# A change to a kernel

A Trainium2 kernel in Tile for eight cores. Each change is traced through the code before it is run; then its result is given, and at the end why.

## The inputs

From the reference program:

~~~python
D_MODEL = 2048
BATCH = 1
SEQ = 512
DEPTH = 1
MEM_LEN = 256
NORM_EPS = 1e-6
DA_HEADS = 8
DA_QK_DIM = 64
DA_V_DIM = 2 * DA_QK_DIM
DA_WIDTH = DA_HEADS * DA_V_DIM
Q_BLOCK = 128
HG_HEADS = 8
HG_DK = 128
HG_DV = 128
HG_WIDTH = HG_HEADS * HG_DV
HG_CHUNK = 64
MIX_WIDTH = DA_WIDTH + HG_WIDTH
DA_Q_COLS = DA_HEADS * 2 * DA_QK_DIM
DA_K_COLS = DA_HEADS * 2 * DA_QK_DIM
DA_V_COLS = DA_WIDTH
HG_KEY_COLS = HG_HEADS * HG_DK
HG_VAL_COLS = HG_HEADS * HG_DV
IN_SIZES = (DA_Q_COLS, DA_K_COLS, DA_V_COLS, HG_KEY_COLS, HG_KEY_COLS, HG_VAL_COLS, HG_VAL_COLS)
IN_COLS = sum(IN_SIZES)
IN_SPLITS = tuple(int(v) for v in np.cumsum(IN_SIZES)[:-1])
REL_BUCKETS = 32
REL_MAX_DIST = 128
CX_HEADS = 4
CX_HEAD_DIM = 128
CX_WIDTH = CX_HEADS * CX_HEAD_DIM
FFN_HIDDEN = ((8 * D_MODEL // 3 + 255) // 256) * 256
kernel_name = "hymba_style_diffattn_hgrn2_hybrid"
~~~

The reference program's inputs, by name, type and shape, before any split over the cores:

~~~text
x: bfloat16 [1, 512, 2048]
mem: bfloat16 [1, 256, 2048]
w_in: bfloat16 [1, 2048, 7168]
w_out: bfloat16 [1, 2048, 2048]
w_cq: bfloat16 [1, 2048, 512]
w_ckv: bfloat16 [1, 2048, 1024]
w_co: bfloat16 [1, 512, 2048]
w_ffn_in: bfloat16 [1, 2048, 11264]
w_ffn_out: bfloat16 [1, 5632, 2048]
mix_pre_g: bfloat16 [1, 2048]
mix_post_g: bfloat16 [1, 2048]
cross_pre_g: bfloat16 [1, 2048]
cross_post_g: bfloat16 [1, 2048]
mem_norm_g: bfloat16 [1, 2048]
ffn_pre_g: bfloat16 [1, 2048]
ffn_post_g: bfloat16 [1, 2048]
da_subln_g: bfloat16 [1, 128]
hg_onorm_g: bfloat16 [1, 128]
lambda_q1: bfloat16 [1, 64]
lambda_k1: bfloat16 [1, 64]
lambda_q2: bfloat16 [1, 64]
lambda_k2: bfloat16 [1, 64]
hg_lb_logits: bfloat16 [1, 1024]
rel_bias: bfloat16 [32, 8]
~~~

## The kernel

This version passes the check below.

~~~python
import numpy as np
import ml_dtypes
from concourse import mybir
import concourse.bass as bass
BF = mybir.dt.bfloat16
F32 = mybir.dt.float32
H16 = mybir.dt.float16
I16 = mybir.dt.int16
A = mybir.AluOpType
F = mybir.ActivationFunctionType
AX = mybir.AxisListType
G8 = [list(range(8))]
ALL = ("core_a", "core_b", "hbm")
NEG = -1.0e30
EPS = 1e-6
SLOT = {3: 0, 4: 1, 0: 2, 1: 3, 2: 4, 5: 5, 6: 6}
BANKS = {"pa": 4, "pm": 2, "pf": 2}
LEVELS = (64, 32, 16, 8, 4, 2, 1)
def input_shard_spec():
    return {
        "w_ckv": (None, None, ALL),
        "w_ffn_out": (None, ALL, None),
    }
def _bucket(d):
    if d < 16:
        return d
    v = 16 + int(np.float32(np.log(np.float32(d) / np.float32(16))) / np.float32(np.log(128 / 16)) * np.float32(16))
    return min(v, 31)
def _consts():
    p = np.arange(128)
    ident = np.eye(128, dtype=np.float32)
    anti = ident[::-1].copy()
    sel = np.zeros((2, 128, 32), np.float32)
    for tl in range(2):
        for q in range(128):
            sel[tl, q, 16 * tl + q % 16] = 1.0
    bfc = np.concatenate([ident, anti, sel[0], sel[1]], axis=1).astype(ml_dtypes.bfloat16)
    hfc = np.concatenate([ident, sel[0], sel[1]], axis=1).astype(np.float16)
    msum = (p[:, None] % 32 == p[None, :] % 32).astype(np.float32) / 2048.0
    msum2 = (p[:, None] % 64 == p[None, :] % 64).astype(np.float32) / 2048.0
    msum16 = (p[:, None] % 16 == p[None, :] % 16).astype(np.float32) / 2048.0
    f32c = np.concatenate([msum2, msum, msum16], axis=1)
    blob = np.concatenate([hfc.view(np.int16), bfc.view(np.int16), f32c.view(np.int16)], axis=1)
    onehot = np.zeros((33, 640), np.float32)
    for y in range(640):
        d = 511 - y
        if d >= 0:
            onehot[_bucket(d), y] = 8.0
        else:
            onehot[32, y] = 1.0
    onehot = onehot.astype(ml_dtypes.bfloat16)
    masks = np.zeros((128, 8, 128), np.int16)
    s = p[:, None]
    t = p[None, :]
    for li, b in enumerate(LEVELS):
        same = (s // (2 * b)) == (t // (2 * b))
        masks[:, li, :] = same & ((s // b) % 2 == 0) & ((t // b) % 2 == 1)
    masks[:, 7, :] = s == t
    return blob, onehot, masks
def kernel(tc, ins, outs):
    nc = tc.nc
    x = ins["x"][0]
    mem = ins["mem"][0]
    w_in = ins["w_in"][0]
    w_out = ins["w_out"][0]
    w_cq = ins["w_cq"][0]
    w_ckv = ins["w_ckv"][0]
    w_co = ins["w_co"][0]
    w_fi = ins["w_ffn_in"][0]
    w_fo = ins["w_ffn_out"][0]
    out = outs[0][0]
    blob, onehot, masks = _consts()
    d_blob = nc.inline_tensor(blob, name="c_blob")
    d_oh = nc.inline_tensor(onehot, name="c_oh")
    d_mask = nc.inline_tensor(masks, name="c_mask")
    d_v = nc.dram_tensor("bias_v", [8, 640], BF)
    d_x2 = nc.dram_tensor("x2_rows", [128, 512], F32)
    pid = nc.sync.partition_id()
    pidg = nc.gpsimd.partition_id()
    with (
        tc.sbuf_pool(name="cst", bufs=1) as cst,
        tc.sbuf_pool(name="wts", bufs=1) as wts,
        tc.sbuf_pool(name="ra", bufs=1) as ra,
        tc.sbuf_pool(name="rb", bufs=1) as rbp,
        tc.sbuf_pool(name="rx", bufs=1) as rx,
        tc.sbuf_pool(name="rw", bufs=1) as rw,
        tc.sbuf_pool(name="rh", bufs=1) as rh,
        tc.sbuf_pool(name="ry", bufs=1) as ry,
        tc.sbuf_pool(name="rz", bufs=1) as rz,
        tc.sbuf_pool(name="act", bufs=1) as act,
        tc.sbuf_pool(name="rot", bufs=2) as rot,
        tc.psum_pool(name="psum", bufs=1) as psp,
        tc.manual_schedule(engines={mybir.EngineType.SP}),
    ):
        def ps(shape, dt=F32, tag="pa"):
            return psp.tile(shape, dt, name=tag, tag=tag, bufs=BANKS[tag])
        nc.scalar.preload_act_table_set("natural_log_exp_and_others")
        epst = cst.tile([128, 1], F32, name="epst")
        nc.vector.memset(epst[:], EPS)
        qz = rh.tile([128, 7, 512], H16, name="qz", offset=0)
        kz = rh.tile([128, 7, 512], H16, name="kz", offset=7168)
        at_in = act.tile([128, 4, 128], H16, name="at_in")
        nc.vector.memset(qz[:], 0.0)
        nc.vector.memset(kz[:], 0.0)
        nc.vector.memset(at_in[:], 0.0)
        xo = rw.tile([128, 1024], BF, name="xo", offset=0)
        xsrc = x[bass.ds(pid * 64, 64), :]
        nc.sync.dma_start(out=xo[:], in_=bass.AP(xsrc.tensor, xsrc.offset, [[1024, 2], [2048, 64], [1, 1024]]))
        mo = rw.tile([128, 512], BF, name="mo", offset=2048)
        msrc = mem[bass.ds(pid * 32, 32), :]
        gmix = cst.tile([16, 128], BF, name="gmix")
        nc.scalar.dma_start(out=gmix[:], in_=ins["mix_pre_g"][0].rearrange("(k p) -> k p", p=128))
        cb = cst.tile([128, 1280], I16, name="cb")
        nc.scalar.dma_start(out=cb[:], in_=d_blob[:])
        chf = cb[:, 0:192].bitcast(H16)
        cbf = cb[:, 192:512].bitcast(BF)
        cf = cb[:, 512:1280].bitcast(F32)
        msum2, msum, msum16 = cf[:, 0:128], cf[:, 128:256], cf[:, 256:384]
        gm4 = cst.tile([4, 512], BF, name="gm4")
        nc.gpsimd.dma_start(out=gm4[:], in_=ins["mem_norm_g"][0].rearrange("(c n) -> c n", c=4))
        g48 = cst.tile([32, 128], BF, name="g48")
        for n, nm in enumerate(("cross_pre_g", "ffn_pre_g")):
            nc.gpsimd.dma_start(out=g48[16 * n : 16 * n + 16, :], in_=ins[nm][0].rearrange("(k p) -> k p", p=128))
        oh = cst.tile([33, 640], BF, name="oh")
        nc.gpsimd.dma_start(out=oh[:], in_=d_oh[:])
        rb = cst.tile([33, 8], BF, name="rb")
        nc.vector.memset(rb[32:33, :], NEG)
        nc.gpsimd.dma_start(out=rb[0:32, :], in_=ins["rel_bias"][:, :])
        lamv = cst.tile([128, 4, 64], BF, name="lamv")
        for n, nm in enumerate(("lambda_q1", "lambda_k1", "lambda_q2", "lambda_k2")):
            nc.gpsimd.dma_start(out=lamv[:, n, :], in_=ins[nm][0:1, :].broadcast_to([128, 64]))
        gv = cst.tile([128, 2, 128], BF, name="gv")
        nc.gpsimd.dma_start(out=gv[:, 0, :], in_=ins["da_subln_g"][0:1, :].broadcast_to([128, 128]))
        nc.gpsimd.dma_start(out=gv[:, 1, :], in_=ins["hg_onorm_g"][0:1, :].broadcast_to([128, 128]))
        ident = cbf[:, 0:128]
        anti = cbf[:, 128:256]
        sel = (cbf[:, 256:288], cbf[:, 288:320])
        ident16 = chf[:, 0:128]
        sel16 = (chf[:, 128:160], chf[:, 160:192])
        win = ra.tile([128, 16, 7, 128], BF, name="win", offset=0)
        wv = w_in.rearrange("(k p) (g c) -> p k g c", p=128, g=7)
        last_win = []
        def sync_dep(inst, on, cls="Sync"):
            tc.add_manual_dep(inst.ins, on.ins.name, mybir.DependencyInfo(getattr(mybir.DependencyClass, cls), mybir.DependencyReason.DATA), reason="order")
        chain = []
        def paced(inst, depth):
            if len(chain) >= depth:
                sync_dep(inst, chain[-depth])
            chain.append(inst)
        def load_win(gs):
            for k in range(0, 16, 4):
                for g in gs:
                    last_win[:] = last_win + [nc.sync.dma_start(out=win[:, k : k + 4, SLOT[g], :], in_=wv[:, k : k + 4, g, bass.ds(pid * 128, 128)])]
        load_win((3, 4))
        nc.sync.dma_start(out=mo[:], in_=bass.AP(msrc.tensor, msrc.offset, [[512, 4], [2048, 32], [1, 512]]))
        def sigmoid(dst, src):
            nc.scalar.activation(dst, src, F.Abs)
            nc.scalar.activation(dst, dst, F.Exp, scale=-1.0)
            nc.scalar.activation(dst, dst, F.Ln, bias=1.0)
            nc.vector.scalar_tensor_tensor(dst, src, 0.0, dst, A.min, A.subtract)
            nc.scalar.activation(dst, dst, F.Exp)
        def rsqrt_cols(dst, src, n, mul=1.0):
            nc.scalar.activation(dst, src, F.Ln, bias=epst[:], scale=mul)
            nc.scalar.activation(dst, dst, F.Exp, scale=-0.5)
        xst = cst.tile([128, 2], F32, name="xst")
        xjk = rw.tile([128, 1024], BF, name="xjk", offset=4096)
        nc.scalar.activation(xjk[:, 0:512], xo[:, 0:512], F.Square, accum_out=xst[:, 0:1])
        nc.vector.scalar_tensor_tensor(xjk[:, 512:1024], xo[:, 512:1024], 1.0, xo[:, 512:1024], A.mult, A.mult, accum_out=xst[:, 1:2])
        rps = ps([128, 1])
        for j in range(2):
            nc.tensor.matmul(rps[:], lhsT=msum2, rhs=xst[:, j : j + 1], start=j == 0, stop=j == 1)
        rx_ = cst.tile([128, 1], F32, name="rx_")
        rsqrt_cols(rx_[:], rps[:], 1)
        gT = cst.tile([128, 4, 16], F32, name="gT")
        gm_ps = ps([128, 16], BF)
        nc.tensor.transpose(gm_ps[:], gmix[:], ident[0:16, 0:16])
        nc.vector.tensor_copy(gT[:, 0, :], gm_ps[:])
        xh = xo[:].bitcast(H16)
        xsend = rw.tile([128, 8, 2, 64], H16, name="xsend", offset=6144)
        xT = [rbp.tile([128, 8, 512], H16, name=f"xT{q}", offset=8192 * q) for q in range(2)]
        for q in range(2):
            nc.vector.tensor_scalar(xh[:, 512 * q : 512 * q + 512], xo[:, 512 * q : 512 * q + 512], rx_[:], None, A.mult)
        for q in range(2):
            tp = ps([128, 4, 2, 64], H16)
            for kk in range(4):
                nc.tensor.transpose(tp[:, kk].rearrange("p c t -> p (c t)"), xh[:, 512 * q + 128 * kk : 512 * q + 128 * kk + 128], ident16)
            gap = gT[:, 0, :].rearrange("p (c k) -> p k c", c=2)[:, 4 * q : 4 * q + 4].unsqueeze(3).broadcast_to([128, 4, 2, 64])
            xready = nc.vector.tensor_mul(xsend[:, 4 * q : 4 * q + 4], tp[:], gap)
        with tc.collective(replica_groups=G8, stream="x", shared_outs=[xT[0][:], xT[1][:]], sems=2) as cc:
            incs = []
            for q in range(2):
                src = xsend[:, 4 * q : 4 * q + 4].rearrange("p k c t -> p (k c t)")
                incs.append(cc.remote_dma_broadcast_einops(xT[q][:], src, remote_sem=cc.sems[q], repeat="R p f -> S p R f"))
            for q in range(2):
                cc.wait_inc(cc.sems[q], incs[q], acquire=[xT[q][:]])
        gT_ps = ps([128, 48], BF)
        gm4v = gm4[:].rearrange("c (p k) -> c k p", k=4)
        for k in range(4):
            nc.tensor.transpose(gT_ps[:, 4 * k : 4 * k + 4], gm4v[:, k], ident[0:4, 0:4])
        nc.tensor.transpose(gT_ps[:, 16:48], g48[:], ident[0:32, 0:32])
        nc.vector.tensor_copy(gT[:, 1, :].rearrange("p (c k) -> p k c", c=4), gT_ps[:, 0:16].rearrange("p (k c) -> p k c", k=4))
        nc.vector.tensor_copy(gT[:, 2:4, :], gT_ps[:, 16:48].rearrange("p (a k) -> p a k", a=2))
        def xk(n):
            q, kk, c = n // 8, (n // 2) % 4, n % 2
            return 8 * c + 4 * q + kk, xT[q][:].rearrange("p R (k c t) -> p k c R t", k=4, c=2)[:, kk, c]
        load_win((0, 1))
        sync_dep(last_win[8], xready)
        vps = ps([8, 512])
        vps2 = ps([8, 128])
        nc.tensor.matmul(vps[:], lhsT=rb[:], rhs=oh[:, 0:512], start=True, stop=True)
        nc.tensor.matmul(vps2[:], lhsT=rb[:], rhs=oh[:, 512:640], start=True, stop=True)
        vsb = cst.tile([8, 640], BF, name="vsb")
        nc.vector.tensor_copy(vsb[:, 0:512], vps[:])
        nc.vector.tensor_copy(vsb[:, 512:640], vps2[:])
        nc.gpsimd.dma_start(out=d_v[:, :], in_=vsb[:])
        tr = cst.tile([128, 512], BF, name="tr")
        row = d_v[bass.ds(pidg, 1), 0:512]
        win_ap = bass.AP(row.tensor, row.offset, [[1, 128], [1, 512]])
        nc.gpsimd.dma_start(out=tr[:], in_=win_ap)
        load_win((2, 5, 6))
        mst = cst.tile([128, 1], F32, name="mst")
        nc.scalar.activation(xjk[:, 0:512], mo[:], F.Square, accum_out=mst[:])
        mps = ps([128, 1])
        nc.tensor.matmul(mps[:], lhsT=msum, rhs=mst[:], start=True, stop=True)
        rm_ = cst.tile([128, 1], F32, name="rm_")
        rsqrt_cols(rm_[:], mps[:], 1)
        mh = mo[:].bitcast(H16)
        nc.vector.tensor_scalar(mh, mo[:], rm_[:], None, A.mult)
        msend = rw.tile([128, 512], H16, name="msend", offset=8192)
        memT = rx.tile([128, 8, 512], H16, name="memT", offset=0)
        tp = ps([128, 4, 4, 32], H16, tag="pm")
        mhv = mh.rearrange("r (p k) -> r k p", k=4)
        for kk in range(4):
            nc.tensor.transpose(tp[:, kk].rearrange("p c t -> p (c t)"), mhv[:, kk], ident16)
        gap = gT[:, 1, :].rearrange("p (c k) -> p k c", c=4).unsqueeze(3).broadcast_to([128, 4, 4, 32])
        nc.vector.tensor_mul(msend[:].rearrange("p (k c t) -> p k c t", k=4, c=4), tp[:], gap)
        with tc.collective(replica_groups=G8, stream="m", shared_outs=[memT[:]], sems=1) as cc:
            inc = cc.remote_dma_broadcast_einops(memT[:], msend[:], remote_sem=cc.sems[0], repeat="R p f -> S p R f")
            mem_trigger = cc.last_trigger
            cc.wait_inc(cc.sems[0], inc, acquire=[memT[:]])
        mask = cst.tile([128, 8, 128], I16, name="mask")
        nc.sync.dma_start(out=mask[:], in_=d_mask[:])
        wckv = wts.tile([128, 16, 128], BF, name="wckv", offset=0)
        nc.sync.dma_start(out=wckv[:].rearrange("p (c k) n -> p c (k n)", c=4), in_=w_ckv.rearrange("(c p k) n -> p c (k n)", c=4, k=4))
        wo = rw.tile([128, 2, 2048], BF, name="wo", offset=16384)
        for b in range(2):
            nc.sync.dma_start(out=wo[:, b, :], in_=w_out[bass.ds(pid * 128 + 1024 * b, 128), :])
        wcq = rw.tile([128, 16, 512], BF, name="wcq", offset=0)
        for k in range(0, 16, 4):
            paced(nc.sync.dma_start(out=wcq[:, k : k + 4, :], in_=w_cq.rearrange("(k p) c -> p k c", p=128)[:, k : k + 4, :]), 3)
        xres = []
        for h in range(2):
            t = act.tile([128, 512], BF, name=f"xres{h}")
            row = x[bass.ds(pid * 16 + 256 * h, 1), :]
            for c in range(4):
                src = bass.AP(row.tensor, row.offset + 512 * c, [[128 * 2048, 2], [2048, 16], [1, 512]])
                nc.sync.dma_start(out=t[32 * c : 32 * c + 32, :], in_=src)
            xres.append(t)
        gpost = {}
        for nm in ("mix_post_g", "cross_post_g", "ffn_post_g"):
            t = cst.tile([128, 512], BF, name=nm)
            g = ins[nm][0:1, :]
            nc.sync.dma_start(out=t[:], in_=bass.AP(g.tensor, g.offset, [[512, 4], [0, 32], [1, 512]]))
            gpost[nm] = t
        qk_mm = {}
        def proj_T(g, R0=0, R1=8):
            p = ps([128, 8, 64], tag="pf")
            for n in range(16):
                k, xv = xk(n)
                mm = nc.tensor.matmul(p[:, R0:R1], lhsT=win[:, k, SLOT[g], :], rhs=xv[:, R0:R1], start=n == 0, stop=n == 15)
            qk_mm[R0 // 4] = mm
            return p[:, R0:R1].rearrange("p R t -> p (R t)")
        pf = proj_T(3)
        az = rh.tile([128, 512], F32, name="az", offset=16384)
        nc.scalar.activation(az[:], pf, F.Abs)
        nc.scalar.activation(az[:], az[:], F.Exp, scale=-1.0)
        nc.scalar.activation(az[:], az[:], F.Ln, bias=1.0)
        lf = rh.tile([128, 512], F32, name="lf", offset=18432)
        lf_op = nc.vector.scalar_tensor_tensor(lf[:], pf, 0.0, az[:], A.min, A.subtract)
        bc = rh.tile([128, 512], F32, name="bc", offset=20480)
        nc.vector.tensor_tensor_scan(bc[:], lf[:], lf[:], 0.0, A.add, A.bypass)
        nc.scalar.activation(az[:], lf[:], F.Exp)
        kh = rh.tile([128, 512], H16, name="kh", offset=22528)
        nc.vector.tensor_scalar(kh[:], az[:], -1.0, 1.0, A.mult, A.add)
        pq = proj_T(4)
        qh = rh.tile([128, 512], H16, name="qh", offset=23552)
        nc.scalar.activation(qh[:], pq, F.Copy)
        lsc = cst.tile([128, 2, 64], F32, name="lsc")
        lsum = cst.tile([128, 2], F32, name="lsum")
        for m in range(2):
            lam_op = nc.vector.scalar_tensor_tensor(lsc[:, m, :], lamv[:, 2 * m, :], 1.0, lamv[:, 2 * m + 1, :], A.mult, A.mult, accum_out=lsum[:, m : m + 1])
            sync_dep(lam_op, lf_op, "NoSync")
        lexp = cst.tile([128, 2], F32, name="lexp")
        nc.scalar.activation(lexp[:], lsum[:], F.Exp)
        nlam = cst.tile([128, 1], F32, name="nlam")
        nc.vector.tensor_sub(nlam[:], lexp[:, 1:2], lexp[:, 0:1])
        nc.vector.tensor_scalar(nlam[:], nlam[:], -0.2, None, A.add)
        gda = cst.tile([128, 128], F32, name="gda")
        lam_op = nc.vector.tensor_scalar(gda[:], gv[:, 0, :], 0.8, None, A.mult)
        ghg = cst.tile([128, 128], F32, name="ghg")
        sync_dep(lam_op, lf_op, "NoSync")
        lam_op = nc.vector.tensor_copy(ghg[:], gv[:, 1, :])
        sync_dep(lam_op, lf_op, "NoSync")
        qd = rh.tile([128, 512], H16, name="qd", offset=24576)
        kd = rh.tile([128, 512], H16, name="kd", offset=25600)
        def qk_half(h):
            for g, dst in ((0, qd), (1, kd)):
                p = proj_T(g, 4 * h, 4 * h + 4)
                nc.scalar.activation(dst[:, 256 * h : 256 * h + 256], p, F.Copy)
        vig = act.tile([128, 4, 384], H16, name="vig")
        sg = act.tile([128, 4, 128], F32, name="sg")
        def proj_tok(i):
            p = ps([128, 384], tag="pf")
            for n in range(16):
                k, xv = xk(n)
                for a in range(2):
                    nc.tensor.matmul(p[64 * a : 64 * a + 64, :], lhsT=xv[:, 2 * i + a], rhs=win[:, k, 4:7, :], start=n == 0, stop=n == 15, skip_group_check=True)
            nc.scalar.activation(vig[:, i, :], p[:], F.Copy)
        pool_ops = []
        def level_ops(b, lo, n, qdst, kdst):
            v = bc[:, lo : lo + 2 * b * n].rearrange("p (n b) -> p n b", b=2 * b)
            if b == 256:
                dd = rh.tile([128, 512], F32, name="ddx", offset=16384)
                ee = rh.tile([128, 512], F32, name="eex", offset=18432)
            else:
                dd = rot.tile([128, 256], F32, name="dd", bufs=2)
                ee = rot.tile([128, 256], F32, name="ee", bufs=2)
            dv = dd[:, 0 : 2 * b * n].rearrange("p (n b) -> p n b", b=2 * b)
            pool_ops.append(nc.gpsimd.tensor_sub(dv, v, v[:, :, b - 1 : b].broadcast_to([128, n, 2 * b])))
            ev = ee[:, 0 : 2 * b * n].rearrange("p (n b) -> p n b", b=2 * b)
            nc.scalar.activation(ev[:, :, 0:b], dv[:, :, 0:b], F.Exp, scale=-1.0)
            nc.scalar.activation(ev[:, :, b : 2 * b], dv[:, :, b : 2 * b], F.Exp)
            qv = qh[:, lo : lo + 2 * b * n].rearrange("p (n b) -> p n b", b=2 * b)
            kv = kh[:, lo : lo + 2 * b * n].rearrange("p (n b) -> p n b", b=2 * b)
            nc.vector.tensor_mul(kdst, kv[:, :, 0:b], ev[:, :, 0:b])
            nc.vector.tensor_mul(qdst, qv[:, :, b : 2 * b], ev[:, :, b : 2 * b])
        kx = act.tile([128, 3, 256], H16, name="kx")
        qx = act.tile([128, 3, 256], H16, name="qx")
        at_x = act.tile([128, 2, 128], H16, name="at_x")
        at_y = act.tile([128, 2, 256], H16, name="at_y")
        def hg_half(h):
            lo = 256 * h
            kd1 = kx[:, h, 0:128].unsqueeze(1)
            qd1 = qx[:, h, 0:128].unsqueeze(1)
            level_ops(128, lo, 1, qd1, kd1)
            for li, b in enumerate(LEVELS):
                n = 128 // b
                qv = qz[:, li, lo : lo + 256].rearrange("p (n b) -> p n b", b=2 * b)
                kv = kz[:, li, lo : lo + 256].rearrange("p (n b) -> p n b", b=2 * b)
                level_ops(b, lo, n, qv[:, :, b : 2 * b], kv[:, :, 0:b])
            px = ps([128, 128])
            nc.tensor.matmul(px[:], lhsT=kx[:, h, 0:128], rhs=qx[:, h, 0:128], start=True, stop=True)
            nc.scalar.activation(at_x[:, h, :], px[:], F.Copy)
            for l2 in range(4):
                pl = ps([128, 2, 2, 128])
                for e in range(2):
                    li = 2 * l2 + e
                    for tl in range(2):
                        t0 = lo + 128 * tl
                        if li < 7:
                            ka, qa = kz[:, li, t0 : t0 + 128], qz[:, li, t0 : t0 + 128]
                        else:
                            ka, qa = kh[:, t0 : t0 + 128], qh[:, t0 : t0 + 128]
                        nc.tensor.matmul(pl[:, e, tl, :], lhsT=ka, rhs=qa, start=True, stop=True, skip_group_check=True)
                for e in range(2):
                    li = 2 * l2 + e
                    nc.vector.copy_predicated(at_in[:, 2 * h : 2 * h + 2, :], mask[:, li, :].unsqueeze(1).broadcast_to([128, 2, 128]), pl[:, e])
        def hg_cross():
            level_ops(256, 0, 1, qx[:, 2, :].unsqueeze(1), kx[:, 2, :].unsqueeze(1))
            py = ps([128, 2, 256])
            for j in range(2):
                nc.tensor.matmul(py[:, j, :], lhsT=kx[:, 2, 128 * j : 128 * j + 128], rhs=qx[:, 2, :], start=True, stop=True, skip_group_check=True)
            nc.scalar.activation(at_y[:], py[:], F.Copy)
        om = [act.tile([128, 256], H16, name=f"om{i}") for i in range(4)]
        ysend = [ry.tile([128, 2048], H16, name=f"ysend{i}", offset=4096 * (i % 2)) for i in range(4)]
        yrecv = [rz.tile([128, 2048], H16, name=f"yrecv{i}", offset=4096 * (i % 2)) for i in range(4)]
        def hg_out(i):
            p = ps([128, 128])
            parts = [(at_in[:, i, :], i)]
            if i % 2 == 1:
                parts.append((at_x[:, i // 2, :], i - 1))
            if i >= 2:
                parts += [(at_y[:, j, 128 * (i - 2) : 128 * (i - 2) + 128], j) for j in range(2)]
            for n, (a, j) in enumerate(parts):
                nc.tensor.matmul(p[:], lhsT=a, rhs=vig[:, j, 128:256], start=n == 0, stop=n == len(parts) - 1)
            th = rot.tile([128, 128], F32, name="th")
            sigmoid(th[:], vig[:, i, 256:384])
            nc.gpsimd.tensor_mul(th[:], th[:], vig[:, i, 256:384])
            nc.gpsimd.tensor_mul(sg[:, i, :], th[:], ghg[:])
            s = rot.tile([128, 1], F32, name="hs")
            junk = rot.tile([128, 128], BF, name="junk")
            nc.scalar.activation(junk[:], p[:], F.Square, accum_out=s[:])
            rsqrt_cols(s[:], s[:], 1, 1.0 / 128)
            nc.vector.scalar_tensor_tensor(om[i][:, 128:256], p[:], s[:], sg[:, i, :], A.mult, A.mult)
        pms = {}
        def da_s(i):
            nk = 128 * (i + 1)
            u0 = 384 - 128 * i
            pm = []
            cs = rot.tile([128, 2], F32, name="cs")
            for m in range(2):
                p = ps([128, 512])
                q = slice(64 * m, 64 * m + 64)
                mm = nc.tensor.matmul(p[:, 0:nk], lhsT=anti, rhs=tr[:, u0:512], start=True, stop=False)
                sync_dep(mm, qk_mm[i // 2], "NoSync")
                nc.tensor.matmul(p[:, 0:nk], lhsT=qd[q, 128 * i : 128 * i + 128], rhs=kd[q, 0:nk], start=False, stop=True)
                mx = rot.tile([128, 1], F32, name="mx", bufs=4)
                nc.vector.reduce_max(mx[:], p[:, 0:nk], AX.X)
                nc.vector.tensor_scalar(mx[:], mx[:], -0.125, None, A.mult)
                e = rot.tile([128, 512], H16, name="pe", bufs=4)
                nc.scalar.activation(e[:, 0:nk], p[:, 0:nk], F.Exp, bias=mx[:], scale=0.125, accum_out=cs[:, m : m + 1])
                pm.append(e)
            nc.vector.reciprocal(cs[:], cs[:])
            nc.vector.tensor_mul(cs[:, 1:2], cs[:, 1:2], nlam[:])
            nc.vector.tensor_scalar(pm[1][:, 0:nk], pm[1][:, 0:nk], cs[:, 1:2], None, A.mult)
            nc.vector.scalar_tensor_tensor(pm[0][:, 0:nk], pm[0][:, 0:nk], cs[:, 0:1], pm[1][:, 0:nk], A.mult, A.add)
            pms[i] = pm
        def da_v(i):
            pm = pms[i]
            tp = ps([128, 4, 128], H16)
            for j in range(i + 1):
                nc.tensor.transpose(tp[:, j, :], pm[0][:, 128 * j : 128 * j + 128], ident16)
            aT = rot.tile([128, 4, 128], H16, name="aT")
            nc.vector.tensor_copy(aT[:, 0 : i + 1, :], tp[:, 0 : i + 1, :])
            po = ps([128, 128])
            for j in range(i + 1):
                nc.tensor.matmul(po[:], lhsT=aT[:, j, :], rhs=vig[:, j, 0:128], start=j == 0, stop=j == i)
            s = rot.tile([128, 1], F32, name="ds")
            junk = rot.tile([128, 128], BF, name="junk")
            nc.scalar.activation(junk[:], po[:], F.Square, accum_out=s[:])
            rsqrt_cols(s[:], s[:], 1, 1.0 / 128)
            nc.vector.scalar_tensor_tensor(om[i][:, 0:128], po[:], s[:], gda[:], A.mult, A.mult)
        def evac(n, dst, src):
            if n % 2 == 0:
                nc.vector.tensor_copy(dst, src)
            else:
                nc.scalar.activation(dst, src, F.Copy)
        def send_rows(dst, src, i):
            with tc.collective(replica_groups=G8, stream=("y", i), shared_outs=[dst[:]], sems=1) as cc:
                inc = cc.remote_dma_broadcast_einops(dst[:], src[:], remote_sem=cc.sems[0], rearrange="R (S r) f -> S (R r) f", sizes={"S": 8, "R": 8})
                cc.wait_inc(cc.sems[0], inc, acquire=[dst[:]])
        def out_proj(i):
            tp = ps([128, 2, 128], H16)
            for b in range(2):
                nc.tensor.transpose(tp[:, b, :], om[i][:, 128 * b : 128 * b + 128], ident16)
            oT = rot.tile([128, 2, 128], H16, name="oT")
            nc.vector.tensor_copy(oT[:], tp[:])
            for n in range(4):
                p = ps([128, 512])
                for b in range(2):
                    nc.tensor.matmul(p[:], lhsT=oT[:, b, :], rhs=wo[:, b, 512 * n : 512 * n + 512], start=b == 0, stop=b == 1)
                evac(n, ysend[i][:, 512 * n : 512 * n + 512], p[:])
            send_rows(yrecv[i], ysend[i], i)
        kvall = act.tile([128, 8, 256], H16, name="kvall")
        vmem = act.tile([128, 2, 512], H16, name="vmem")
        def mem_kv():
            mv = memT[:].rearrange("p R (k c t) -> p k c R t", k=4, c=4)
            p = ps([128, 8, 32], tag="pm")
            for k in range(16):
                nc.tensor.matmul(p[:], lhsT=wckv[:, k, :], rhs=mv[:, k % 4, k // 4], start=k == 0, stop=k == 15)
            kvs = act.tile([128, 256], H16, name="kvs")
            nc.scalar.activation(kvs[:], p[:].rearrange("p R t -> p (R t)"), F.Copy)
            with tc.collective(replica_groups=G8, stream="kv", shared_outs=[kvall[:]], sems=1) as cc:
                inc = cc.remote_dma_broadcast_einops(kvall[:], kvs[:], remote_sem=cc.sems[0], repeat="R p f -> S p R f")
                cc.wait_inc(cc.sems[0], inc, acquire=[kvall[:]])
            tp = ps([128, 2, 4, 128], H16, tag="pm")
            for mb in range(2):
                for hd in range(4):
                    nc.tensor.transpose(tp[:, mb, hd, :], kvall[:, 4 + hd, 128 * mb : 128 * mb + 128], ident16)
            nc.vector.tensor_copy(vmem[:], tp[:].rearrange("p m h d -> p m (h d)"))
        def row_rstd(src, nm, ms=None):
            s = rot.tile([128, 1], F32, name=nm + "s")
            junk = rot.tile([128, 512], BF, name="junk5", bufs=1)
            nc.scalar.activation(junk[:, 0 : src.shape[-1]], src, F.Square, accum_out=s[:])
            p = ps([128, 1], tag="pm")
            nc.tensor.matmul(p[:], lhsT=msum if ms is None else ms, rhs=s[:], start=True, stop=True)
            r = rot.tile([128, 1], F32, name=nm + "r")
            rsqrt_cols(r[:], p[:], 1)
            return r
        def reduce_rows(rec, sl, after=None):
            p = ps([128, 512], tag="pm")
            for c in range(4):
                for tl in range(2):
                    mm = nc.tensor.matmul(p[32 * c : 32 * c + 32, :], lhsT=sl[tl], rhs=rec[tl][:, 512 * c : 512 * c + 512], start=tl == 0, stop=tl == 1, skip_group_check=True)
                    if after is not None:
                        sync_dep(mm, after, "NoSync")
            return p
        def diag(r, nm):
            d = rot.tile([128, 128], H16, name="diag", bufs=2)
            nc.vector.tensor_scalar(d[:], ident16, r, None, A.mult)
            return d
        def gained(p, gain, dt=F32, nm="yn"):
            y = rot.tile([128, 512], dt, name=nm, bufs=1)
            nc.vector.tensor_mul(y[:], p[:], gain[:])
            return y
        hsend = [act.tile([128, 512], H16, name=f"hsend{h}") for h in range(2)]
        hall = [[rh.tile([128, 8, 256], H16, name=f"hall{h}{q}", offset=8192 * h + 4096 * q) for q in range(2)] for h in range(2)]
        x2s = []
        def middle(h):
            p = reduce_rows(yrecv[2 * h : 2 * h + 2], sel16, ffn_mm.get((0, 0)))
            r0 = row_rstd(p[:], f"x1_{h}")
            y = gained(p, gpost["mix_post_g"], H16, "y16")
            d0 = diag(r0[:], "d0")
            tp = ps([128, 4, 4, 32], tag="pm")
            for kk in range(4):
                dst = tp[:, kk].rearrange("p c t -> p (c t)")
                nc.tensor.matmul(dst, lhsT=xres[h][:, 128 * kk : 128 * kk + 128], rhs=ident, start=True, stop=False, skip_group_check=True)
                nc.tensor.matmul(dst, lhsT=y[:, 128 * kk : 128 * kk + 128], rhs=d0[:], start=False, stop=True, skip_group_check=True)
            h1T = rot.tile([128, 4, 4, 32], H16, name="h1T", bufs=1)
            gap = gT[:, 2, :].rearrange("p (c k) -> p k c", c=4).unsqueeze(3).broadcast_to([128, 4, 4, 32])
            nc.vector.tensor_mul(h1T[:], tp[:], gap)
            x1 = act.tile([128, 512], F32, name=f"x1_{h}")
            nc.vector.scalar_tensor_tensor(x1[:], y[:], r0[:], xres[h][:], A.mult, A.add)
            r1 = row_rstd(x1[:], f"c{h}")
            pq = ps([128, 128], tag="pm")
            for hd in range(4):
                for k in range(16):
                    nc.tensor.matmul(pq[:, 32 * hd : 32 * hd + 32], lhsT=wcq[:, k, 128 * hd : 128 * hd + 128], rhs=h1T[:, k % 4, k // 4, :], start=k == 0, stop=k == 15, skip_group_check=True)
            qx_ = rot.tile([128, 128], H16, name="qxs", bufs=1)
            nc.vector.tensor_copy(qx_[:], pq[:])
            psc = ps([128, 256], tag="pm")
            for hd in range(4):
                nc.tensor.matmul(psc[32 * hd : 32 * hd + 32, :], lhsT=qx_[:, 32 * hd : 32 * hd + 32], rhs=kvall[:, hd, :], start=True, stop=True, skip_group_check=True)
            mx = rot.tile([128, 1], F32, name="cmx")
            nc.vector.reduce_max(mx[:], psc[:], AX.X)
            rs = rot.tile([128, 1], F32, name="crs")
            nc.vector.tensor_scalar(rs[:], r1[:], 128.0 ** -0.5, None, A.mult)
            nc.vector.scalar_tensor_tensor(mx[:], mx[:], -1.0, rs[:], A.mult, A.mult)
            pe = rot.tile([128, 256], H16, name="cpe", bufs=1)
            ss = rot.tile([128, 1], F32, name="css")
            nc.scalar.activation(pe[:], psc[:], F.Exp, bias=mx[:], scale=rs[:], accum_out=ss[:])
            nc.vector.reciprocal(ss[:], ss[:])
            nc.vector.tensor_scalar(pe[:], pe[:], ss[:], None, A.mult)
            tp = ps([128, 2, 128], H16, tag="pm")
            for mb in range(2):
                nc.tensor.transpose(tp[:, mb, :], pe[:, 128 * mb : 128 * mb + 128], ident16)
            pT = rot.tile([128, 2, 128], H16, name="cpT", bufs=1)
            nc.vector.tensor_copy(pT[:], tp[:])
            po = ps([128, 128], tag="pm")
            for hd in range(4):
                for mb in range(2):
                    nc.tensor.matmul(po[:, 32 * hd : 32 * hd + 32], lhsT=vmem[:, mb, 128 * hd : 128 * hd + 128], rhs=pT[:, mb, 32 * hd : 32 * hd + 32], start=mb == 0, stop=mb == 1, skip_group_check=True)
            ox = rot.tile([128, 128], H16, name="cox", bufs=1)
            nc.vector.tensor_copy(ox[:], po[:])
            py = ps([128, 512], tag="pm")
            for hd in range(4):
                for c in range(4):
                    nc.tensor.matmul(py[32 * c : 32 * c + 32, :], lhsT=ox[:, 32 * hd : 32 * hd + 32], rhs=wco[:, hd, 512 * c : 512 * c + 512], start=hd == 0, stop=hd == 3, skip_group_check=True)
            ry_ = row_rstd(py[:], f"x2_{h}")
            y = gained(py, gpost["cross_post_g"])
            x2h = rot.tile([128, 512], H16, name="x2h", bufs=1)
            nc.vector.scalar_tensor_tensor(x2h[:], y[:], ry_[:], x1[:], A.mult, A.add)
            r2 = row_rstd(x2h[:], f"f{h}")
            x2 = rh.tile([128, 512], F32, name=f"x2_{h}", offset=16384 + 2048 * h)
            nc.vector.scalar_tensor_tensor(x2[:], y[:], ry_[:], x1[:], A.mult, A.add)
            x2s.append(x2)
            d2 = diag(r2[:], "d2")
            with tc.collective(replica_groups=G8, stream=("h", h), shared_outs=[hall[h][0][:], hall[h][1][:]], sems=2) as cc:
                incs = []
                for q in range(2):
                    tp = ps([128, 2, 4, 32], tag="pm")
                    for kk in range(2):
                        c0 = 128 * (2 * q + kk)
                        nc.tensor.matmul(tp[:, kk].rearrange("p c t -> p (c t)"), lhsT=x2h[:, c0 : c0 + 128], rhs=d2[:], start=True, stop=True, skip_group_check=True)
                    gap = gT[:, 3, :].rearrange("p (c k) -> p k c", c=4)[:, 2 * q : 2 * q + 2].unsqueeze(3).broadcast_to([128, 2, 4, 32])
                    piece = hsend[h][:, 256 * q : 256 * q + 256]
                    nc.vector.tensor_mul(piece.rearrange("p (k c t) -> p k c t", k=2, c=4), tp[:], gap)
                    incs.append(cc.remote_dma_broadcast_einops(hall[h][q][:], piece, remote_sem=cc.sems[q], repeat="R p f -> S p R f"))
                for q in range(2):
                    cc.wait_inc(cc.sems[q], incs[q], acquire=[hall[h][q][:]])
        hid = [(ra, wts)[h].tile([128, 6, 256], BF, name=f"hid{h}", offset=(24576, 0)[h]) for h in range(2)]
        zsend = [ry.tile([128, 2048], BF, name=f"zsend{i}", offset=4096 * (i % 2)) for i in range(4)]
        zrecv = [rz.tile([128, 2048], BF, name=f"zrecv{i}", offset=4096 * (i % 2)) for i in range(4)]
        ffn_mm = {}
        def ffn_in(h, js):
            hv = [hall[h][q][:].rearrange("p R (k c T r) -> p k c T R r", k=2, c=4, T=2) for q in range(2)]
            for j in js:
                p = ps([128, 2, 256], tag="pa")
                m = 128 if j < 5 else 64
                for u in range(2 if j < 5 else 1):
                    for n in range(16):
                        kk, c = n // 4, n % 4
                        mm = nc.tensor.matmul(p[:, u, :], lhsT=wfi[u][:, 4 * c + kk, 128 * j : 128 * j + 128], rhs=hv[kk // 2][:, kk % 2, c], start=n == 0, stop=n == 15, skip_group_check=True)
                ffn_mm[h, j] = mm
                gate = p[0:m, 0, :]
                up = p[:, 1, :] if j < 5 else p[64:128, 0, :]
                th = rot.tile([128, 256], F32, name="fth", bufs=2)
                sigmoid(th[0:m, :], gate)
                nc.vector.tensor_mul(th[0:m, :], th[0:m, :], gate)
                nc.vector.tensor_mul(hid[h][0:m, j, :], th[0:m, :], up)
        def ffn_out(h, T):
            i = 2 * h + T
            for n in range(4):
                p = ps([128, 512], tag="pa")
                for j in range(6):
                    m = 128 if j < 5 else 64
                    nc.tensor.matmul(p[:], lhsT=hid[h][0:m, j, 128 * T : 128 * T + 128], rhs=wfo[0:m, j, 512 * n : 512 * n + 512], start=j == 0, stop=j == 5)
                evac(n, zsend[i][:, 512 * n : 512 * n + 512], p[:])
            send_rows(zrecv[i], zsend[i], i)
        fin = [rh.tile([128, 8, 512], BF, name=f"fin{h}", offset=8192 * h) for h in range(1)]
        def finish(h):
            p = reduce_rows(zrecv[2 * h : 2 * h + 2], sel)
            r = row_rstd(p[:], f"z{h}")
            y = gained(p, gpost["ffn_post_g"])
            o = act.tile([128, 512], BF, name=f"x3_{h}")
            nc.vector.scalar_tensor_tensor(o[:], y[:], r[:], x2s[h][:], A.mult, A.add)
            with tc.collective(replica_groups=G8, stream=("f", h), shared_outs=[fin[h][:]], sems=1) as cc:
                inc = cc.remote_dma_broadcast_einops(fin[h][:], o[:], remote_sem=cc.sems[0], repeat="R p f -> S p R f")
                cc.wait_inc(cc.sems[0], inc, acquire=[fin[h][:]])
            for c in range(4):
                for tl in range(2):
                    r0 = 256 * h + 128 * tl
                    dst = out[r0 : r0 + 128, 512 * c : 512 * c + 512].rearrange("(R r) f -> r R f", r=16)
                    eng = nc.sync if (c + tl) % 2 == 0 else nc.scalar
                    eng.dma_start(out=dst, in_=fin[h][32 * c + 16 * tl : 32 * c + 16 * tl + 16, :, :])
        gp8 = cst.tile([128, 256], BF, name="gp8")
        g = ins["ffn_post_g"][0:1, :]
        nc.gpsimd.dma_start(out=gp8[:], in_=bass.AP(g.tensor, g.offset, [[256, 8], [0, 16], [1, 256]]))
        x2p = []
        finT = [rh.tile([128, 8, 256], BF, name=f"finT{T}", offset=8192 + 4096 * T) for T in range(2)]
        def x2_eighths():
            nc.gpsimd.dma_start(out=d_x2[:, :], in_=x2s[1][:])
            for T in range(2):
                x2p.append(rx.tile([128, 256], F32, name=f"x2p{T}", offset=1024 * T))
                for c in range(4):
                    src = bass.AP(d_x2, (32 * c + 16 * T) * 512, [[256, 2], [512, 16], [1, 256]])
                    nc.gpsimd.dma_start(out=x2p[T][32 * c : 32 * c + 32, :], in_=src)
        def finish_tile(T):
            p = ps([128, 256], tag="pm")
            for c in range(4):
                for a in range(2):
                    c0 = 256 * (2 * c + a)
                    nc.tensor.matmul(p[32 * c : 32 * c + 32, :], lhsT=sel[a], rhs=zrecv[2 + T][:, c0 : c0 + 256], start=a == 0, stop=a == 1, skip_group_check=True)
            r = row_rstd(p[:], f"zt{T}", msum16)
            y = rot.tile([128, 256], F32, name="yt", bufs=1)
            nc.vector.tensor_mul(y[:], p[:], gp8[:])
            o = rx.tile([128, 256], BF, name=f"x3t{T}", offset=2048 + 512 * T)
            nc.vector.scalar_tensor_tensor(o[:], y[:], r[:], x2p[T][:], A.mult, A.add)
            with tc.collective(replica_groups=G8, stream=("t", T), shared_outs=[finT[T][:]], sems=1) as cc:
                inc = cc.remote_dma_broadcast_einops(finT[T][:], o[:], remote_sem=cc.sems[0], repeat="R p f -> S p R f")
                cc.wait_inc(cc.sems[0], inc, acquire=[finT[T][:]])
            for c in range(8):
                r0 = 256 + 128 * T
                dst = out[r0 : r0 + 128, 256 * c : 256 * c + 256].rearrange("(R r) f -> r R f", r=16)
                eng = nc.sync if c % 2 == 0 else nc.scalar
                eng.dma_start(out=dst, in_=finT[T][16 * c : 16 * c + 16, :, :])
        def _w(f, n):
            def g(*a):
                with nc.named_scope(n + '_'.join(str(q)[:2] for q in a)):
                    return f(*a)
            return g
        qk_half = _w(qk_half, 'qk_half')
        da_s = _w(da_s, 'da_s')
        da_v = _w(da_v, 'da_v')
        proj_tok = _w(proj_tok, 'proj_tok')
        hg_half = _w(hg_half, 'hg_half')
        hg_cross = _w(hg_cross, 'hg_cross')
        hg_out = _w(hg_out, 'hg_out')
        out_proj = _w(out_proj, 'out_proj')
        mem_kv = _w(mem_kv, 'mem_kv')
        x2_eighths = _w(x2_eighths, 'x2_eighths')
        middle = _w(middle, 'middle')
        finish_tile = _w(finish_tile, 'finish_tile')
        ffn_in = _w(ffn_in, 'ffn_in')
        ffn_out = _w(ffn_out, 'ffn_out')
        finish = _w(finish, 'finish')
        qk_half(0)
        da_s(0)
        da_s(1)
        proj_tok(0)
        proj_tok(1)
        hg_half(0)
        sync_dep(mem_trigger, pool_ops[7], "NoSync")
        da_v(0)
        da_v(1)
        hg_out(0)
        hg_out(1)
        out_proj(0)
        out_proj(1)
        qk_half(1)
        mem_kv()
        wco = rx.tile([128, 4, 2048], BF, name="wco", offset=0)
        for k in range(4):
            paced(nc.sync.dma_start(out=wco[:, k, :], in_=w_co[128 * k : 128 * k + 128, :]), 3)
        proj_tok(2)
        proj_tok(3)
        wfg = ra.tile([128, 16, 768], BF, name="wfg", offset=0)
        wfu = rbp.tile([128, 16, 704], BF, name="wfu", offset=0)
        wfi = (wfg, wfu)
        hg_half(1)
        hg_cross()
        middle(0)
        da_s(2)
        da_s(3)
        da_v(2)
        da_v(3)
        hg_out(2)
        hg_out(3)
        out_proj(2)
        out_proj(3)
        fv = w_fi.rearrange("(k p) c -> p k c", p=128)
        for c0, cn, kn in ((0, 256, 8), (256, 448, 4)):
            for u in range(2):
                for k in range(0, 16, kn):
                    src = fv[:, k : k + kn, bass.ds(pid * 704 + 5632 * u + c0, cn)]
                    paced(nc.sync.dma_start(out=wfi[u][:, k : k + kn, c0 : c0 + cn], in_=src), 3)
        nc.gpsimd.tensor_copy(wfg[:, :, 704:768], wfu[:, :, 640:704])
        ffn_in(0, (0,))
        middle(1)
        x2_eighths()
        wfo = rw.tile([128, 6, 2048], BF, name="wfo", offset=0)
        for j in range(5):
            paced(nc.sync.dma_start(out=wfo[:, j, :], in_=w_fo[128 * j : 128 * j + 128, :]), 3)
        nc.sync.dma_start(out=wfo[0:64, 5, :], in_=w_fo[640:704, :])
        ffn_in(0, range(1, 6))
        ffn_out(0, 0)
        ffn_out(0, 1)
        finish(0)
        ffn_in(1, range(6))
        ffn_out(1, 0)
        ffn_out(1, 1)
        finish_tile(0)
        finish_tile(1)
~~~

## The check

Each version is built for the chip and then run in the instruction-level simulator with its race detector on. The run must end, and the outputs must be finite and agree with the reference within bounds. A version can fail by a data race, a semaphore race, a deadlock, NaN or inf, wrong values, a read of memory that it has not written, or a refusal by the build. The simulator fills memory that was never written with NaN and refuses most reads of bytes that still belong to an earlier tile. Tile gives a tile its slot at its first write; tiles of one tag take their slots in the order in which the code first writes them, while other ready work may be reordered; a deadlock over slots is found when the kernel is built. The race detector takes semaphore waits and drains, with what follows from them, as order. Queue order serves between TensorE's matmuls and transposes, except in the row-tile case below; on another engine it does not order a compute instruction's write after an earlier compute instruction's read, whatever the distance. It also counts as data races, when nothing orders them, two engines on one PSUM bank and 32-partition quadrant, reads included; two matmuls from different row tiles of one tiling mode into one bank and quadrant; and two Pool instructions in which different Q7 cores both read or both write the same 16 partitions, the cores being counted from each operand's start partition. A wait on an engine's compute instruction covers its earlier compute instructions. Most reads of SBUF or PSUM bytes last written under another tensor's name are refused, padding included.

## Change 1, to the kernel above

~~~diff
--- before.py
+++ after.py
@@ -435,9 +435,11 @@
                 nc.vector.tensor_copy(dst, src)
             else:
                 nc.scalar.activation(dst, src, F.Copy)
+        triggers = []
         def send_rows(dst, src, i):
             with tc.collective(replica_groups=G8, stream=("y", i), shared_outs=[dst[:]], sems=1) as cc:
                 inc = cc.remote_dma_broadcast_einops(dst[:], src[:], remote_sem=cc.sems[0], rearrange="R (S r) f -> S (R r) f", sizes={"S": 8, "R": 8})
+                triggers.append(cc.last_trigger)
                 cc.wait_inc(cc.sems[0], inc, acquire=[dst[:]])
         def out_proj(i):
             tp = ps([128, 2, 128], H16)
@@ -668,8 +670,8 @@
         da_s(0)
         da_s(1)
         proj_tok(0)
+        hg_half(0)
         proj_tok(1)
-        hg_half(0)
         sync_dep(mem_trigger, pool_ops[7], "NoSync")
         da_v(0)
         da_v(1)
@@ -681,15 +683,18 @@
         mem_kv()
         wco = rx.tile([128, 4, 2048], BF, name="wco", offset=0)
         for k in range(4):
-            paced(nc.sync.dma_start(out=wco[:, k, :], in_=w_co[128 * k : 128 * k + 128, :]), 3)
+            ld = nc.sync.dma_start(out=wco[:, k, :], in_=w_co[128 * k : 128 * k + 128, :])
+            if k == 0:
+                sync_dep(ld, triggers[1])
+            paced(ld, 3)
         proj_tok(2)
+        middle(0)
         proj_tok(3)
         wfg = ra.tile([128, 16, 768], BF, name="wfg", offset=0)
         wfu = rbp.tile([128, 16, 704], BF, name="wfu", offset=0)
         wfi = (wfg, wfu)
         hg_half(1)
         hg_cross()
-        middle(0)
         da_s(2)
         da_s(3)
         da_v(2)
~~~

### Trace

1. The hunks, in order.
 - `send_rows`: a `triggers` list takes `cc.last_trigger` per call. No buffer changes.
 - `hg_half(0)` moves ahead of `proj_tok(1)`. This touches rot `dd`/`ee`, PSUM `pa` against `pf`, `qz`/`kz` and `pool_ops`.
 - `wco` loads: k=0 gains a Sync dependency on `triggers[1]`, and pacing stays at 3.
 - `middle(0)` moves from after `hg_cross()` to between `proj_tok(2)` and `proj_tok(3)`. This touches `pm`, rh bytes (`hall[0]`, `x2_0`), `wco`, `kvall`, `vmem` and `yrecv[0:2]`.

2. Is `triggers[1]` present and the right one? `out_proj(0)` and `out_proj(1)` both run before the `wco` loop. Each calls `send_rows` once, so the list has length 2 and index 1 is the i=1 trigger. `triggers = []` stands before the first call. The later z sends append entries 2 and up, which nothing reads. This closes.

3. Can the SP wait hang? SP keeps its code order, so everything behind `ld` is held.
 - Trigger 1 needs `ysend[1]`, which needs `om[1]`, `wo` and `vig`. The loads of `win`, `wo` and `mask` all precede `ld` on SP.
 - `wcq`, `xres` and the gains also precede it, and `wckv` for `mem_kv` does too.
 - Peers run the same code, and the first use of `yrecv[0]`/`[1]` has no earlier owner.
 No path from trigger 1 returns to `ld` or a later SP load. `paced` still appends `ld` once, so chain positions do not move.

4. Does `hg_half(0)` before `proj_tok(1)` break anything? `hg_half(0)` reads `kh`, `qh`, `bc` and `mask`, never `vig`. Its PSUM tiles are `pa`; `proj_tok` uses `pf`. `level_ops` appends 1+7=8 Pool ops, so `pool_ops[7]` is the eighth, as before. `hg_out(1)` and `da_v(1)` read `vig[:, 1]` and still follow `proj_tok(1)`. This closes.

5. Inputs of `middle(0)`: `yrecv[0:2]` from `out_proj(0)`/`out_proj(1)`; `kvall` and `vmem` from `mem_kv()`; `wco` from the loads just above; `gT`, `wcq`, `xres` and `gpost` from earlier lines. `ffn_mm.get((0, 0))` is None in either position. `x2s` still receives h=0 first. All are written before the first read.

6. Overlap of `hall[0]`. It covers rh 0..8192. `qz` is 0..7168 and `kz` 7168..14336, both still written and read by `hg_half(1)`, now later in code. Does this destroy or lock? A slot comes at the first write, after release by all accessors of the old tile. So `hall[0]` must wait for the last matmuls of `hg_half(1)`. Does `hg_half(1)` need the tail of `middle(0)`? It takes `dd`, `ee`, `pa`, `kx`, `qx`, `at_in` and `at_x`; `middle` takes `pm` and rot names of its own. No tag is shared, and engines other than SP may run ready work ahead. No cycle is found.

7. Overlap of `x2_0`. It is rh 16384..18432, exactly `ddx` of `hg_cross()`. `x2_0` lives until `finish(0)`. If it took the bytes first, `ddx` would wait for `finish(0)`. That needs `zrecv[0]`, whose bytes follow `yrecv[2]`, which `out_proj(2)` fills through `hg_out(2)` and `at_y` from `hg_cross`: a cycle. Which is written first? The tags differ, so code order does not bind them.
 - The `ddx` subtraction needs only `bc` and the release of `az`, both early; it does not use the two `dd` slots.
 - `x2_0` needs attention, `out_proj(0)`/`out_proj(1)`, two exchanges, `mem_kv`, gated `wco` and all of cross attention.
 Pool therefore has idle room for `ddx` long before `x2_0` is ready. `x2_0` then waits for two ScalarE exps, which need `ddx` and `eex` at 18432, formerly `lf`. The cycle is possible only if slots followed code order.

8. `pm` order: `mem_kv` before `middle(0)` holds, and no other `pm` user lies between the old and new places. Two slots rotate as before. The tail's `pm` tiles are read by VectorE into `hsend`; only `middle(1)` and `finish` come behind them.

9. `wco` covers rx 0..16384 over `memT`; its writes wait for the matmuls of `mem_kv()`, which precede in code. `wfg` over `win` still follows `proj_tok(3)` in code, and `wfu` over `xT` likewise.

10. Weighing: no unordered access or changed arithmetic appears. The riskiest access is `x2_0` over `ddx`; it closes on the early readiness of `pool_ops.append(nc.gpsimd.tensor_sub(dv, v, ...))` for b=256. The remaining danger is a slot deadlock at build. The forecast is a pass.

Verdict before the run: it passes the check (chance of passing: 62 in 100).

### Result

The version deadlocked.

~~~text
concourse.bass_interp.DeadlockException: Deadlock detected!
Tile ddx_1199 (needed by I-1201, InstTensorTensor from kernel.py::329) is waiting for a slot of tag 'offset=16384 bytes=2048 bufs=1 align_bytes=32' of pool 'rh' (bufs=1); all of that tag's slots are held by x2_0_1054.
Tile wfo_1647 (needed by I-1648, InstDMACopy from kernel.py::718) is waiting for a slot of tag 'offset=0 bytes=24576 bufs=1 align_bytes=32' of pool 'rw' (bufs=1); live tiles on the bytes of that tag's free slots: wcq_284, wo_281.
Tile fin0_403 (needed by I-1941, InstRemoteDMABroadcastHostgenTriggerAnt from kernel.py::609) is waiting for a slot of tag 'offset=0 bytes=8192 bufs=1 align_bytes=32' of pool 'rh' (bufs=1); live tiles on the bytes of that tag's free slots: hall00_389, hall01_390.
If the tiles on a line above must be live at the same time, raise bufs= for their tag or give some of them another tag.
If tiles on the same bytes must be live at the same time, give one of them other bytes, for example with offset= or a larger ring window.
Core 0, ins I-1202, InstActivation from kernel.py::331 deadlocked waiting for instruction I-1201, InstTensorTensor from kernel.py::329 to complete in instruction I-1202
Core 0, ins I-1203, InstActivation from kernel.py::332 deadlocked waiting for instruction I-1201, InstTensorTensor from kernel.py::329 to complete in instruction I-1203
Core 0, ins I-1204, InstTensorTensor from kernel.py::335 deadlocked waiting for instruction I-1202, InstActivation from kernel.py::331 to complete in instruction I-1204
Core 0, ins I-1205, InstTensorTensor from kernel.py::336 deadlocked waiting for instruction I-1203, InstActivation from kernel.py::332 to complete in instruction I-1205
Core 0, ins I-1207, InstMatmult from kernel.py::372 deadlocked waiting for instruction I-1205, InstTensorTensor from kernel.py::336 to complete in instruction I-1207
[cut]
~~~

## Trying a fix

Step 7 names the cycle but wrongly lets readiness break it: overlapping offset tiles keep code order. `ddx_1199` (I-1201) waits for `x2_0_1054`, live until `finish(0)`; moving `middle(0)` set it off. `x2_0` needs bytes owing nothing to later first writes; `bc`'s at 20480 add no space.

~~~diff
--- before.py
+++ after.py
@@ -554,5 +554,5 @@
             nc.vector.scalar_tensor_tensor(x2h[:], y[:], ry_[:], x1[:], A.mult, A.add)
             r2 = row_rstd(x2h[:], f"f{h}")
-            x2 = rh.tile([128, 512], F32, name=f"x2_{h}", offset=16384 + 2048 * h)
+            x2 = rh.tile([128, 512], F32, name=f"x2_{h}", offset=(20480, 18432)[h])
             nc.vector.scalar_tensor_tensor(x2[:], y[:], ry_[:], x1[:], A.mult, A.add)
             x2s.append(x2)
~~~

`ddx` then follows only `az`, and `x2_0` at 20480..22528 follows `bc`, whose last reader is the `hg_cross()` subtraction; nothing there needs `middle(0)`. No later tile takes those bytes, and `x2_1` stays behind `eex`. The new risk is that `x2_0` waits for a reader later in the code, as `hall[0]` already does over `qz` and `kz`. A second lock hidden behind `hall[0]` is possible but no path to one appears, so a pass is likely. Chance of passing: 82 in 100.

The patched version passed the check.

The run confirms that moving `x2_0` onto `bc`'s bytes removes the slot cycle and that no second lock lay behind it; the patched version was not run on a chip. It cures the fault and keeps every move of the change. It gives up one overlap: the write of `x2_0` must wait for the subtractions of `hg_half(1)` and `hg_cross()`. Calling `hg_cross()` before `middle(0)` would be another place to mend.

## Why change 1 failed

The deciding rule comes from the check's account of Tile and holds for overlapping tiles placed by offset too: their first writes keep program order, each waiting for the last use of the tile before it. Before the change `hg_cross()` stood ahead of `middle(0)`, so `ddx` came and went before `x2_0` claimed the bytes. Swapping the two calls removed that protection.

On a chip. The build stops while the instructions are being ordered, so no program exists and nothing reaches a chip.

The trace in hindsight. Step 7 went wrong. It built the right ring, then dismissed it with "The tags differ, so code order does not bind them". It took the tile names for the tags, while the message shows a tag named by offset and size. The code printed equal offsets, sizes and pools with `bufs=1`, and the diff swapped the two first writes. That was enough to treat code order as binding, and the order then made the ring certain. The estimate of Pool's idle time had no bearing, because a free engine gives `ddx` no right to pass `x2_0`. Step 10 rested on the same dismissal.

Step 2 gives the z sends entries 2 and up of `triggers`; `out_proj(2)` and `out_proj(3)` append entries 2 and 3, and the z sends take 4 to 7. Step 8 also left `finish_tile` out of the later `pm` users. Nothing follows from either slip. Step 6's reading is borne out by the patched version, where `hall[0]` still waits for the last uses of `qz` and `kz` in `hg_half(1)` and the check passes.

To carry over. When a change moves a block past another and the two write tiles that overlap in one pool, whether or not offset and size are equal, treat the first writes as bound to code order, and check whether any use of the tile now written first depends on work that needs the tile written second.
